# A change to a kernel

A Trainium2 kernel in raw Bass. Each change is traced through the code before it is run; then its result is given, and at the end why.

## The inputs

From the reference program:

~~~python
D_MODEL = 1024
BATCH = 1
SEQ = 256
DEPTH = 2
D_FF = 2816
NORM_EPS = 1e-6
LRU_WIDTH = 512
LRU_HEADS = 8
LRU_HEAD_DIM = LRU_WIDTH // LRU_HEADS
LRU_CONV_WIDTH = 4
LRU_C = 8.0
MLA_HEADS = 8
QK_NOPE_DIM = 64
QK_ROPE_DIM = 32
V_HEAD_DIM = 64
Q_LORA_RANK = 384
KV_LORA_RANK = 256
ROPE_THETA = 10000.0
Q_BLOCK = 128
CONV_CH = 512
CONV_WIDTH = 31
N_BRANCH = 3
IN_A = 2 * LRU_WIDTH
IN_B = Q_LORA_RANK + KV_LORA_RANK + QK_ROPE_DIM
IN_C = 2 * CONV_CH
IN_G = N_BRANCH * D_MODEL
D_IN = IN_A + IN_B + IN_C + IN_G
MAX_POS_OFFSET = 4096
HEAD_DIM = 64
FOX_HEADS = 4
NSA_HEADS = 8
NSA_KV_GROUPS = 2
DIL_HEADS = 4
MIX_WIDTH = (FOX_HEADS + NSA_HEADS + DIL_HEADS) * HEAD_DIM
DIL_PATTERNS = ((128, 1), (512, 4), (2048, 16))
ROPE_THETA_2 = 500000.0
ROPE_DIM = HEAD_DIM // 4
CMP_BLOCK = 32
CMP_STRIDE = 16
CMP_HIDDEN = 4 * HEAD_DIM
SEL_BLOCK = 64
SEL_TOPK = 16
NSA_WINDOW = 512
CONV_WIDTH_2 = 3
RMS_EPS = 1e-6
NEG_INF = -1e30
FORCE_SCORE = 1e9
N_IN = sum(IN_SPLITS)
def setup_inputs(seed=0):
    out = dict(first_inputs(seed))
    for name, value in second_inputs(seed + 1).items():
        if name != "x":
            out[name + "_2"] = value
    return out
def setup_inputs(seed=0):
    import zlib
    import numpy as np
    out = dict(_drawn_inputs(seed))
    spreads = {}
    factors = {'ffn1_norm': 3.328,
     'lru_b_gate': 32.303,
     'q_norm': 8.0,
     'kv_norm': 5.043,
     'conv_ln_g': 2.842,
     'ffn2_norm': 3.959,
     'b_nsa_gate_2': 8.0,
     'cmp_pos_k_2': 4.987,
     'conv_b_2': 4.937,
     'conv_ln_b': 5.925,
     'conv_b_out': 3.657}
    for name, (base, spread) in spreads.items():
        noise = np.random.default_rng([zlib.crc32(name.encode()), seed]).standard_normal(out[name].shape)
        drawn = base * np.exp(spread * noise) if base else spread * noise
        out[name] = __import__('jax').numpy.asarray(drawn.astype(out[name].dtype))
    for name, factor in factors.items():
        out[name] = (out[name] * factor).astype(out[name].dtype)
    return out
~~~

## The kernel

This version passes the check below. Parts that the changes do not touch are left out, as marked.

~~~python
import concourse.bass as bass
from concourse import mybir
from contextlib import ExitStack
import numpy as np
F32 = mybir.dt.float32
F32R = mybir.dt.float32r
I32 = mybir.dt.int32
ACT = mybir.ActivationFunctionType
ALU = mybir.AluOpType
AX = mybir.AxisListType
T = 256
P = 128
# ... lines 13 to 21 left out
AHEAD = 3
# ... lines 23 to 29 left out
UNIT_ORDER1 = ([("pa", i) for i in range(4)]
               + [("pb", 0), ("pb", 1), ("lr", 0), ("pb", 2)]
# ... lines 32 to 35 left out
UNIT_BLOCKS1 = dict(pa=16, pb=16, lr=8, pc=16, uq=12, uk=16, A=12, B=12, C=12, O=16)
# ... lines 37 to 55 left out
def first_steps():
    s = [("pa", i) for i in range(4)] + [("pb", 0), ("pb", 1)]
    s += [("lr", 0), ("lr", 1), ("li", 0), ("li", 1)]
# ... lines 59 to 61 left out
    for u in range(8):
        s.append(("A", u))
# ... lines 64 to 69 left out
    for u in range(8):
        s.append(("B", u))
# ... lines 72 to 75 left out
    return s + [("C", t) for t in range(8)] + [("O", i) for i in range(5)]
# ... lines 77 to 81 left out
FREER = dict(pb="a", pc="v", pa="a", stat_lat="a", uq="v", uk="a", uv="a", lr="a", li="a", S="v", T="a", V="v",
             A="v", C="a", B="v", O="v", stat_mu="v", stat_ln="a", stat="a", up="v", down="v")
# ... lines 84 to 88 left out
        self.freed_until, main, last, self.before = {"a": 0, "v": 0}, 0, {}, {}
        for kind, i in steps:
# ... lines 91 to 123 left out
def used_marks1(mark):
    out = [mark["up0", j] for j in range(FT)]
    out += [mark["down0", t] - 1 + half for t in range(KT) for half in range(2)]
    last = {("lr", 0): ("li", 1), ("uq", 0): ("uq", 1), ("uq", 2): ("uq", 3), ("uk", 0): ("uv", 1)}
# ... lines 128 to 168 left out
FREER2 = dict(f="a", R="v", va="a", vb="a", ca=None, cmp="a", ct="a", c2="a", SC="v", TC="a", cum="v", S="v", T="a", V=None, W="v",
              O="a", stat="a", up="v", down="a")
# ... lines 171 to 193 left out
def build(nc, io):
    with ExitStack() as ctx:
# ... lines 196 to 448 left out
        class Splitter:
            def __init__(self, one, units):
                self.one, self.next, self.units = one, 0, units
            def until(self, s):
                while self.next <= min(s, self.units - 1):
                    self.one(self.next)
                    self.next += 1
# ... lines 456 to 559 left out
        def ffn_act(act, l, w, at, n, split):
# ... lines 561 to 569 left out
            with act.Fori(0, 4) as it:
                for u in range(4):
                    gated(u, it * 4, u % 2, lambda: split_hi(act, st, work, l, at + u + AHEAD, it * 4, it * 2, floor))
            split.next = at + 16 + AHEAD
            for j in range(16, FT):
                gated(j, 0, j % 2, lambda: split.until(at + j + AHEAD))
            base = at + FT + AHEAD
# ... lines 577 to 585 left out
            split.until(base + 2 * 6 + 1)
            residual(6, 0)
            split.until(base + 2 * 7)
            residual(7, 0)
        def ffn_dve(dve, l, w, at, n, split):
# ... lines 591 to 599 left out
            with dve.Fori(0, 4) as it:
                for u in range(4):
                    gated(u, it * 4, u % 2, lambda: split_lo(dve, st, l, at + u + AHEAD, it * 4))
            split.next = at + 16 + AHEAD
            for j in range(16, FT):
                gated(j, 0, j % 2, lambda: split.until(at + j + AHEAD))
            base = at + FT + AHEAD
# ... lines 607 to 616 left out
            split.until(base + 2 * 6 + 1)
            residual(6, 0)
            split.until(base + 2 * 7)
# ... lines 620 to 668 left out
        UNIT_OF = {u: MIX1_AT + n for n, u in enumerate(UNIT_ORDER1)}
        for u, same in ((("lr", 1), ("lr", 0)), (("li", 0), ("lr", 0)), (("li", 1), ("lr", 0)), (("uq", 1), ("uq", 0)),
                        (("uq", 3), ("uq", 2)), (("uk", 1), ("uk", 0)), (("uv", 0), ("uk", 0)), (("uv", 1), ("uk", 0))):
            UNIT_OF[u] = UNIT_OF[same]
        BRANCH_VEC = dict(A=0, C=16, B=8)
        FIRST1 = STEPS1[0]
        O_TILES = [(0, 1), (2, 3), (4, 5), (6,), (7,)]
        def mixer1_pe(pe, l):
            st, work = first, work1
            for kind, i in STEPS1:
                g = (kind, i)
                s = UNIT_OF.get(g)
# ... lines 681 to 691 left out
                    pe.wait_ge(*work.bank_free(l, g))
                    for at, src in parts:
                        n = src.shape[1]
                        for t in range(n):
                            last = pe.matmul(out[:, at:at + T], ones, src[:, t], start=t == 0, stop=t == n - 1)
                    last.then_inc(work.done_sem.sem, 1)
                    continue
                if kind == "S":
                    pe.wait_ge(*q_ready(l, i // 2 + 1))
                    if i == 0:
                        pe.wait_ge(*key_rope_ready(l, 1))
                        pe.wait_ge(*work.taken(l, ("uk", 1)))
                    scores_pe(pe, work, l, g, q1[0:NOPE + ROPE, i], k1[0:NOPE + ROPE, i])
                    continue
                if kind == "T":
                    transpose_pe(pe, work, l, g, probs_ready(l, i + 1), probs1, i % 2)
                    continue
                if kind == "V":
                    pe.wait_ge(*work.taken(l, ("T", 2 * i + 1)))
                    pe.wait_ge(*work.bank_free(l, g))
                    if i == 0:
                        pe.wait_ge(*work.taken(l, ("uv", 1)))
                    for e in range(2):
                        h = 2 * i + e
                        last = values_pe(pe, out[64 * e:64 * e + 64, 0:T],
                                         [v1[:, m, h * VD:(h + 1) * VD] for m in range(2)], probs_t1, e)
                    last.then_inc(work.done_sem.sem, 1)
                    continue
                pe.wait_ge(*st.lo_ready(l, s + 1))
                pe.wait_ge(*work.bank_free(l, g))
                if kind in ("pb", "pc", "pa"):
                    if g == FIRST1:
                        first_products(pe, n1, l, 1, [(out[:, 0:T], s, 0)])
                    for half in range(g == FIRST1, 2):
                        for k in range(KT):
                            last = product(pe, out[:, half * T:half * T + T], s, half * KT + k, h_hi[:, k], h_lo[:, k],
                                           k == 0, k == KT - 1)
                elif kind == "uq":
                    pe.wait_ge(*lat_split(l, 1))
                    for half in range(2):
                        for k in range(3):
                            last = product(pe, out[:, half * T:half * T + T], s, 6 * (i % 2) + 3 * half + k, lat_hi[:, k],
                                           lat_lo[:, k], k == 0, k == 2)
                elif kind == "uk":
                    for half in range(2):
                        for k in range(2):
                            last = product(pe, out[:, half * T:half * T + T], s, 4 * i + 2 * half + k, lat_hi[:, 3 + k],
                                           lat_lo[:, 3 + k], k == 0, k == 1)
                elif kind == "uv":
                    for k in range(2):
                        last = tokens_product(pe, out[:, 0:512], s, 8 * P + 512 * k, 512, lat_hi[:, 3 + k, i * P:(i + 1) * P],
                                              lat_lo[:, 3 + k, i * P:(i + 1) * P], k == 0, k == 1)
                elif kind in ("lr", "li"):
                    pe.wait_ge(*xa_split(l, 1))
                    for half in range(2):
                        t = 2 * i + half
                        last = product(pe, out[:, half * T:half * T + T], s, (4 if kind == "li" else 0) + t, xa_hi[:, t],
                                       xa_lo[:, t], True, True)
                elif kind in ("A", "C", "B"):
                    for k in range(KT):
                        product(pe, out[:, 0:T], s, k, h_hi[:, k], h_lo[:, k], k == 0, k == KT - 1)
                    y_hi, y_lo = dict(A=(ya_hi, ya_lo), B=(o1_hi, o1_lo), C=(cv_hi, cv_lo))[kind]
                    if i == 0:
                        pe.wait_ge(*(ya_split(l, 1) if kind == "A" else cv_split(l, 1) if kind == "C"
                                     else work.taken(l, ("V", 3))))
                    for k in range(4):
                        last = product(pe, out[:, T:2 * T], s, KT + k, y_hi[:, k], y_lo[:, k], k == 0, k == 3)
                elif kind == "O":
                    for half, t in enumerate(O_TILES[i]):
                        for k in range(KT):
                            if t == 0:
                                pe.wait_ge(*m_split(l, k + 1))
                            last = product(pe, out[:, half * T:half * T + T], s, half * KT + k, m_hi[:, k], m_lo[:, k],
                                           k == 0, k == KT - 1)
                last.then_inc(work.done_sem.sem, 1)
        def lam_root_act(act, l):
            act.wait_ge(*lam_ready(l, 1))
            act.activation(derived[:, 28:32], derived[:, 24:28], ACT.Exp, scale=-1.0).then_inc(lam_exp.sem, 1)
        def mixer1_act(act, l, split):
            st, work = first, work1
# ... lines 772 to 778 stand in the diff
                    lam_root_act(act, l)
                if g == ("pb", 0):
                    act.wait_ge(*xa_ready(l, 1))
                    act.activation(xa_hi[:], xa[:], ACT.Copy).then_inc(xa_hi_ready.sem, 1)
                if kind == "pb":
                    act.wait_ge(*work.done(l, g))
                    for half in range(2):
                        t, src = 2 * i + half, out[:, half * T:half * T + T]
                        if t < 5:
                            act.activation(scr[:, t], src, ACT.Square, bias=col("b_pb", t))
                            last = act.activation(lat[:, t], src, ACT.Identity, bias=col("b_pb", t))
                        else:
                            act.activation(key_pe[64:P], src[64:P], ACT.Identity,
                                           bias=col("b_pb", 5, rows=slice(64, P))).then_inc(work.freed_sem(g), 1)
                            last = None
                    if last is not None:
                        last.then_inc(work.freed_sem(g), 1)
                    if i == 1:
                        act.preload_act_table_set(SIGMOID)
                    if i == 2:
                        act.wait_ge(*ratio_ready(l, 1))
                        act.activation(r_g[:], r_g[:], ACT.Exp, scale=0.5).then_inc(root_ready.sem, 1)
                elif kind == "stat_lat":
                    act.wait_ge(*work.done(l, g))
                    act.activation(lat_acc[:, 0:T], out[:, 0:T], ACT.Ln, scale=1.0 / 384, bias=eps_col)
                    act.activation(lat_acc[:, T:2 * T], out[:, T:2 * T], ACT.Ln, scale=1.0 / 256, bias=eps_col)
                    act.drain().then_inc(work.freed_sem(g), 1)
                    act.activation(lat_acc, lat_acc, ACT.Exp, scale=-0.5).then_inc(lat_std.sem, 1)
                    act.wait_ge(*lat_normed(l, 1))
                    act.activation(lat_hi[:], lat[:], ACT.Copy).then_inc(lat_hi_ready.sem, 1)
                    act.wait_ge(*ya_made(l, 1))
                    act.activation(ya_hi[:], xa[:], ACT.Copy).then_inc(ya_hi_ready.sem, 1)
                elif kind == "pc":
                    act.wait_ge(*work.done(l, g))
                    if i >= 2:
                        act.wait_ge(*work.taken(l, ("pc", i - 2)))
                    act.activation(gate[:, i % 2], out[:, T:2 * T], ACT.Sigmoid, bias=col("b_pc", 4 + i)).then_inc(sig_ready.sem, 1)
                elif kind == "pa":
                    act.wait_ge(*work.done(l, g))
                    act.activation(pad_r[:, i, LRU_TAPS - 1:], out[:, 0:T], ACT.Identity, bias=col("b_pa", i))
                    act.activation(gelu[:, i], out[:, T:2 * T], ACT.Gelu_apprx_tanh,
                                   bias=col("b_pa", 4 + i)).then_inc(work.freed_sem(g), 1)
                elif kind == "uq":
                    act.wait_ge(*work.done(l, g))
                    act.activation(q1[0:64, 2 * i:2 * i + 2], out[0:64, :].rearrange("p (h t) -> p h t", h=2),
                                   ACT.Copy).then_inc(q_nope_ready.sem, 1)
                elif kind == "uk":
                    act.wait_ge(*work.done(l, g))
                    for e in range(2):
                        last = act.activation(k1[0:64, 4 * i + e:4 * i + 4:2],
                                              out[64 * e:64 * e + 64, :].rearrange("p (h t) -> p h t", h=2), ACT.Copy)
                    last.then_inc(work.freed_sem(g), 1)
                elif kind == "uv":
                    act.wait_ge(*work.done(l, g))
                    act.activation(v1[:, i], out[:, :], ACT.Copy).then_inc(work.freed_sem(g), 1)
                elif kind in ("lr", "li"):
                    act.wait_ge(*work.done(l, g))
                    into, bias = (r_g, "lru_br") if kind == "lr" else (i_g, "lru_bi")
                    for half in range(2):
                        t = 2 * i + half
                        last = act.activation(into[:, t], out[:, half * T:half * T + T], ACT.Sigmoid, bias=col(bias, t))
                    last.then_inc(work.freed_sem(g), 1)
                    if g == ("li", 1):
                        split.until(UNIT_OF[g] + AHEAD)
                        act.drain()
                        act.wait_ge(*rate_ready(l, 1))
                        for t in range(4):
                            act.activation(a_t[:, t], r_g[:, t], ACT.Exp, scale=derived[:, 32 + t:33 + t])
                        for t in range(4):
                            act.activation(r_g[:, t], r_g[:, t], ACT.Tanh, scale=derived[:, 32 + t:33 + t])
                        act.preload_act_table_set(LOG_EXP)
                        act.drain()
                        act.activation(ratio, r_g[:], ACT.Ln, scale=-2.0, bias=tiny_col)
                        act.drain()
                        act.activation(r_g[:], r_g[:], ACT.Ln, scale=-1.0, bias=ones[:, 0:1]).then_inc(decay_ready.sem, 1)
                elif kind == "S":
                    softmax_act_exp(act, probs1, row1, i % 2, max_ready(l, i + 1), exp_ready)
                    softmax_act_norm(act, probs1, row1, i % 2, sums_ready(l, i + 1), probs_ready)
                elif kind == "T":
                    act.wait_ge(*work.done(l, g))
                    if i >= 2:
                        act.wait_ge(*work.done(l, ("V", i // 2 - 1)))
                    act.activation(probs_t1[:, i % 2, :], out[:, 0:384], ACT.Copy).then_inc(work.freed_sem(g), 1)
                elif kind == "V":
                    act.wait_ge(*work.done(l, g))
                    act.activation(o1_hi[:, i], out[:, 0:T], ACT.Copy).then_inc(o_hi_ready.sem, 1)
                elif kind in ("A", "B", "C"):
                    n = "ABC".index(kind) * KT + i
                    act.wait_ge(*work.done(l, g))
                    if n >= 2:
                        act.wait_ge(*merge_step(l, n - 1))
                    last = act.activation(gate[:, i % 2], out[:, 0:T], ACT.Tanh, scale=0.5,
                                          bias=derived[:, BRANCH_VEC[kind] + i:BRANCH_VEC[kind] + i + 1])
                    if kind == "C":
                        act.activation(y_b[:, i % 2], out[:, T:2 * T], ACT.Identity,
# ... lines 874 to 882 stand in the diff
                    act.activation(std[:], out[:, 0:T], ACT.Ln, scale=1.0 / 512, bias=eps_col)
                    act.drain().then_inc(work.freed_sem(g), 1)
                    act.activation(std[:], std[:], ACT.Exp, scale=-0.5).then_inc(ln_std.sem, 1)
                    act.preload_act_table_set(SILU)
                    act.wait_ge(*ln_made(l, 1))
                    for t in range(4):
                        act.activation(conv[:, t], conv[:, t], ACT.Silu, scale=col("ln_g", t), bias=col("ln_b", t))
                    act.drain()
                    act.activation(cv_hi[:], conv[:], ACT.Copy).then_inc(cv_hi_ready.sem, 1)
                elif kind == "stat_mu":
                    act.wait_ge(*centred(l, 1))
                    act.activation(i_g[:], conv[:], ACT.Square).then_inc(centred_sq.sem, 1)
                elif kind == "O":
                    for t in O_TILES[i]:
                        act.wait_ge(*x_mixed(l, t + 1))
                        square(act, n1, l, KT * 2 + t + 1, x[:, t], t % 2)
        def log1p_series(dve, e, out, s, s2):
            dve.tensor_scalar(s, e, 2.0, None, ALU.add)
            dve.drain()
            dve.reciprocal(s, s)
            dve.drain()
            dve.tensor_tensor(s, s, e, ALU.mult)
            dve.drain()
            dve.tensor_tensor(s2, s, s, ALU.mult)
            dve.drain()
            dve.tensor_scalar(out, s2, 1.0 / 17, None, ALU.mult)
            for n in (15, 13, 11, 9, 7, 5, 3):
                dve.drain()
                dve.scalar_tensor_tensor(out, out, 1.0 / n, s2, ALU.add, ALU.mult)
            dve.drain()
            dve.scalar_tensor_tensor(out, out, 1.0, s, ALU.add, ALU.mult)
            dve.drain()
            dve.tensor_scalar(out, out, 2.0, None, ALU.mult)
            dve.drain()
        TAPS_AT = dict(pc=5, uq=2, uk=3, uv=3, S=2, A=6, B=9)
        def mixer1_dve(dve, l, split):
            st, work = first, work1
            def taps():
                for pair, j in ((pair, j) for pair in range(2) for j in range(CONV_TAPS)):
                    dve.drain()
                    for t in range(2 * pair, 2 * pair + 2):
                        w = col("dw_w", CONV_TAPS * t + j)
                        if j == 0:
                            last = dve.tensor_scalar(conv[:, t], glu[:, t, 0:T], w, col("dw_b", t), ALU.mult, ALU.add)
                        else:
                            last = dve.scalar_tensor_tensor(conv[:, t], glu[:, t, j:j + T], w, conv[:, t], ALU.mult, ALU.add)
                        if j == CONV_TAPS - 1 and t == 3:
                            last.then_inc(conv_ready.sem, 1)
                        yield
            dve.memset(glu[:, :, 0:CONV_TAPS - 1], 0.0)
            dve.memset(pad_r[:, :, 0:LRU_TAPS - 1], 0.0)
            tap = taps()
            def convolve(n):
                for _ in range(n):
                    next(tap, None)
            for kind, i in EVAC1:
                g = (kind, i)
                out = work.out(g)
                if g in UNIT_OF and not (kind == "C" and i >= 6):
                    split.until(UNIT_OF[g] + AHEAD)
                if kind == "pa":
                    if i == 0:
                        lam = vec[:, VEC1["lam"]:VEC1["lam"] + 4]
                        dve.tensor_scalar(derived[:, 36:40], lam, -1.0, None, ALU.mult)
                        dve.drain()
                        dve.tensor_tensor(derived[:, 24:28], derived[:, 36:40], lam, ALU.max).then_inc(lam_ready.sem, 1)
                        dve.tensor_scalar(derived[:, 0:24], vec[:, VEC1["b_gate"]:VEC1["b_gate"] + 24], 0.5, None, ALU.mult)
                    if i == 1:
                        dve.wait_ge(*lam_exp(l, 1))
                        log1p_series(dve, derived[:, 28:32], derived[:, 40:44], derived[:, 44:48], derived[:, 48:52])
                        dve.tensor_scalar(derived[:, 36:40], derived[:, 36:40], 0.0, None, ALU.max)
                        dve.drain()
                        dve.tensor_tensor(derived[:, 40:44], derived[:, 40:44], derived[:, 36:40], ALU.add)
                        dve.drain()
                        dve.tensor_scalar(derived[:, 32:36], derived[:, 40:44], -8.0, None, ALU.mult).then_inc(rate_ready.sem, 1)
                    dve.wait_ge(*work.taken(l, g))
                    for j in range(LRU_TAPS):
                        w = col("lru_w", LRU_TAPS * i + j)
                        if j == 0:
                            dve.tensor_scalar(xa[:, i], pad_r[:, i, 0:T], w, col("lru_b", i), ALU.mult, ALU.add)
                        else:
                            dve.drain()
                            last = dve.scalar_tensor_tensor(xa[:, i], pad_r[:, i, j:j + T], w, xa[:, i], ALU.mult, ALU.add)
                    if i == 3:
                        last.then_inc(xa_ready.sem, 1)
                elif kind == "pb" and i == 0:
                    dve.wait_ge(*xa_hi_ready(l, 1))
                    dve.tensor_tensor(xa_lo[:], xa[:], xa_hi[:].bitcast(F32), ALU.subtract).then_inc(xa_split.sem, 1)
                elif g == ("li", 1):
                    dve.wait_ge(*decay_ready(l, 1))
                    dve.tensor_tensor(r_g[:], ratio, r_g[:], ALU.subtract).then_inc(ratio_ready.sem, 1)
                    dve.tensor_tensor(i_g[:], i_g[:], xa[:], ALU.mult)
                elif kind == "pb" and i == 2:
                    dve.drain()
                    dve.wait_ge(*root_ready(l, 1))
                    dve.tensor_tensor(i_g[:], i_g[:], r_g[:], ALU.mult)
                    dve.drain()
                    for t in range(4):
                        dve.tensor_tensor_scan(xa[:, t], a_t[:, t], i_g[:, t], 0.0, ALU.mult, ALU.add)
                    dve.drain()
                    dve.tensor_tensor(xa[:], xa[:], gelu[:], ALU.mult).then_inc(ya_made.sem, 1)
                elif kind == "stat_lat":
                    dve.wait_ge(*lat_std(l, 1))
                    for t in range(5):
                        gain = col("q_norm", t) if t < 3 else col("kv_norm", t - 3)
                        r = lat_acc[:, 0:T] if t < 3 else lat_acc[:, T:2 * T]
                        last = dve.scalar_tensor_tensor(lat[:, t], lat[:, t], gain, r, ALU.mult, ALU.mult)
                    last.then_inc(lat_normed.sem, 1)
                    dve.wait_ge(*lat_hi_ready(l, 1))
                    dve.tensor_tensor(lat_lo[:], lat[:], lat_hi[:].bitcast(F32), ALU.subtract).then_inc(lat_split.sem, 1)
                    dve.wait_ge(*ya_hi_ready(l, 1))
                    dve.tensor_tensor(ya_lo[:], xa[:], ya_hi[:].bitcast(F32), ALU.subtract).then_inc(ya_split.sem, 1)
                elif kind == "pc":
                    dve.wait_ge(*sig_ready(l, i + 1))
                    dve.scalar_tensor_tensor(glu[:, i, CONV_TAPS - 1:], out[:, 0:T], col("b_pc", i), gate[:, i % 2],
                                             ALU.add, ALU.mult).then_inc(work.freed_sem(g), 1)
                    if i == 1:
                        dve.tensor_tensor(rope_t[64:96, 0, 0:T], key_pe[64:96], trig1[64:96], ALU.mult)
                        dve.tensor_tensor(rope_t[64:96, 1, 0:T], key_pe[96:128], trig1[96:128], ALU.mult).then_inc(key_terms.sem, 1)
                        convolve(TAPS_AT[kind])
                    if i > 1:
                        convolve(TAPS_AT[kind])
                elif kind == "uq":
                    dve.drain()
                    if i == 0:
                        dve.wait_ge(*key_rope_ready(l, 1))
                    dve.wait_ge(*q_nope_ready(l, i + 1))
                    view = out[:, :].rearrange("p (h t) -> p h t", h=2)
                    a, b = (rope_t[64:96, e, :].rearrange("p (h t) -> p h t", h=2) for e in range(2))
                    dve.tensor_tensor(a, view[64:96], trig1[64:96].unsqueeze(1).to_broadcast([32, 2, T]), ALU.mult)
                    dve.tensor_tensor(b, view[96:128], trig1[96:128].unsqueeze(1).to_broadcast([32, 2, T]),
                                      ALU.mult).then_inc(work.freed_sem(g), 1)
                    dve.drain()
                    dve.tensor_tensor(q1[64:96, 2 * i:2 * i + 2], a, b, ALU.add).then_inc(q_ready.sem, 1)
                    convolve(TAPS_AT[kind])
                elif kind in ("uk", "uv"):
                    convolve(TAPS_AT[kind])
                elif kind == "S":
                    if i >= 2:
                        dve.wait_ge(*work.done(l, ("T", i - 2)))
                    softmax_dve_max(dve, work, l, g, MLA_SCALE, causal, probs1, row1, i % 2, max_ready)
                    convolve(TAPS_AT[kind])
                    softmax_dve_sums(dve, row1, i % 2, exp_ready(l, i + 1), sums_ready)
                elif kind == "V":
                    dve.wait_ge(*o_hi_ready(l, i + 1))
# ... lines 1028 to 1037 stand in the diff
                        dve.wait_ge(*work.taken(l, g))
                        dve.scalar_tensor_tensor(sq[:, i % 2], gate[:, i % 2], 1.0, y_b[:, i % 2], ALU.add, ALU.mult)
                    else:
                        dve.wait_ge(*gate_ready(l, KT + i + 1))
                        dve.scalar_tensor_tensor(sq[:, i % 2], gate[:, i % 2], 1.0, out[:, T:2 * T], ALU.add,
                                                 ALU.mult).then_inc(work.freed_sem(g), 1)
                    dve.drain()
                    dve.tensor_tensor(merged[:, i], merged[:, i], sq[:, i % 2], ALU.add).then_inc(merge_step.sem, 1)
                    if kind == "B":
                        convolve(TAPS_AT[kind] if i < MU_AFTER - 1 else 4 * CONV_TAPS)
                        if i == KT - 1:
                            dve.wait_ge(*cv_hi_ready(l, 1))
                            dve.tensor_tensor(cv_lo[:], conv[:], cv_hi[:].bitcast(F32), ALU.subtract).then_inc(cv_split.sem, 1)
                    if kind == "C":
                        dve.wait_ge(*m_hi_ready(l, i + 1))
                        dve.tensor_tensor(m_lo[:, i], merged[:, i], m_hi[:, i].bitcast(F32),
                                          ALU.subtract).then_inc(m_split.sem, 1)
                        split.until(UNIT_OF[g] + AHEAD)
                elif kind == "stat_mu":
                    dve.wait_ge(*work.done(l, g))
                    dve.tensor_scalar(std[:], out[:, 0:T], 1.0 / 512, None, ALU.mult).then_inc(work.freed_sem(g), 1)
                    dve.drain()
                    dve.tensor_tensor(conv[:], conv[:], std[:].unsqueeze(1).to_broadcast([P, 4, T]),
                                      ALU.subtract).then_inc(centred.sem, 1)
                elif kind == "stat_ln":
                    dve.wait_ge(*ln_std(l, 1))
                    dve.tensor_tensor(conv[:], conv[:], std[:].unsqueeze(1).to_broadcast([P, 4, T]),
                                      ALU.mult).then_inc(ln_made.sem, 1)
                elif kind == "O":
                    dve.wait_ge(*work.done(l, g))
                    for half, t in enumerate(O_TILES[i]):
                        last = dve.scalar_tensor_tensor(x[:, t], out[:, half * T:half * T + T], 0.5, x[:, t], ALU.mult,
                                                        ALU.add).then_inc(x_mixed.sem, 1)
                    dve.drain().then_inc(work.freed_sem(g), 1)
        def mixer1_pool(pool, l):
            pool.drain()
            pool.wait_ge(*key_terms(l, 1))
            pool.tensor_tensor(k1[64:96], rope_t[64:96, 0, 0:T].unsqueeze(1).to_broadcast([32, QKV_HEADS, T]),
                               rope_t[64:96, 1, 0:T].unsqueeze(1).to_broadcast([32, QKV_HEADS, T]),
                               ALU.add).then_inc(key_rope_ready.sem, 1)
        def c2(name, n=0, rows=slice(0, P), width=1):
            return const2[rows, CONST2[name] + n:CONST2[name] + n + width]
        def v2(name, n=0, rows=slice(0, P), width=1):
            return vec[rows, bass.ds(n + VEC2[name], width)]
        def head2(n):
            kind, i, e = HEADS2[n]
            rows = slice(64 * e, 64 * e + 64)
            if kind in ("sel", "win"):
                keys, at = (KS, 0) if kind == "sel" else (KW, GROUPS * HD)
                head = i + 4 * e
                values = [v2b[:, m, at + e * HD:at + (e + 1) * HD] for m in range(2)]
                return rows, NQ + i, keys, values, causal, gates2[:, :, 3 * head + (1 if kind == "sel" else 2)]
            head = 2 * i + e
            q, k, at, bias = (FQ, FK, 0, fox_bias[:, head]) if kind == "fox" else (DQ, DK, 256, c2("dil", width=384))
            return rows, q + i, k + i, [v2a[:, m, at + head * HD:at + (head + 1) * HD] for m in range(2)], bias, None
        ROTATED_ORDER = list(ROTATED)
        qk_rot = sq[:].rearrange("p a t -> p (a t)")
        def mixer2_pe(pe, l):
            st, work = second, work2
            for kind, i in STEPS2:
                g = (kind, i)
                out = work.out(g)
                opens = kind not in ("V", "W", "cmp") or (kind != "cmp" and HEADS2[i][2] == 0 and HEADS2[i][0] != "win")
                reads = {"R": [("f", i)], "SC": [("c2", 0)], "ct": [("cmp", 1)], "S": [("f", 5)] if i == 16 else [], "V": [("T", i)],
                         "W": [("T", i)], "O": [last_in_tile(0)] if i == 0 else []}.get(kind, [])
                work.wait_banks_free(pe, l, [g] if opens else [], reads)
                if g in UNIT_OF2:
                    s = UNIT_OF2[g]
                    pe.wait_ge(*st.lo_ready(l, s + 1))
                if g == ("f", 0):
                    first_products(pe, n2, l, 0, [(out[:, 0:T], s, 0)])
                if kind == "f":
                    for half, t in enumerate(F_TILES[i]):
                        for k in range(KT):
                            if (g, half) != (("f", 0), 0):
                                last = product(pe, out[:, half * T:half * T + T], s, half * KT + k, h_hi[:, k], h_lo[:, k],
                                               k == 0, k == KT - 1)
                elif kind == "R":
                    for half, t in enumerate(ROTATED[i]):
                        last = pe.matmul(out[:, half * T:half * T + T], c2("perm", width=P), feat[:, t], start=True, stop=True)
                elif kind in ("va", "vb"):
                    s = UNIT_OF2[kind, 0]
                    pe.wait_ge(*st.lo_ready(l, s + 2))
                    width = 512 if kind == "va" else VB_COLS
                    for k in range(KT):
                        last = tokens_product(pe, out[:, 0:width], s + k // 4, (k % 4) * width, width,
                                              h_hi[:, k, i * P:(i + 1) * P], h_lo[:, k, i * P:(i + 1) * P], k == 0, k == KT - 1)
                elif kind in ("ca", "cmp"):
                    pe.wait_ge(*win_split(l, 1))
                    for j in range(8):
                        at = 512 * i + 32 * (j + 8 * (kind == "cmp"))
                        last = tokens_product(pe, out[:, 0:2 * P], s, 2 * P * j, 2 * P, win_hi[:, at:at + P], win_lo[:, at:at + P],
# ... lines 1130 to 1201 left out
        def mixer2_act(act, l, split):
            st, work = second, work2
            for kind, i in STEPS2:
                g = (kind, i)
                out = work.out(g)
                if g in UNIT_OF2:
                    split.until(UNIT_OF2[g] + AHEAD)
# ... lines 1209 to 1268 left out
        def mixer2_dve(dve, l, split):
# ... lines 1270 to 1272 left out
            for kind, i in STEPS2:
                g = (kind, i)
                out = work.out(g)
                if g in UNIT_OF2:
                    split.until(UNIT_OF2[g] + AHEAD)
# ... lines 1278 to 1385 left out
        def ffn2_act(act, l, split):
# ... lines 1387 to 1404 left out
            for j in range(2):
                gated(j, 0, lambda: split.until(at + j + AHEAD))
            with act.Fori(0, 4) as it:
                for u in range(2, 6):
                    gated(u, it * 4, lambda: split_hi(act, st, work, l, at + u + AHEAD, it * 4, it * 2, floor))
            split.next = at + 18 + AHEAD
            for j in range(18, FT):
                gated(j, 0, lambda: split.until(at + j + AHEAD))
            high_part(FT - 1, 0)
            base = at + FT + AHEAD
# ... lines 1415 to 1425 left out
            split.until(base + 2 * 7)
            output(6, 0)
            output(7, 0)
        def ffn2_dve(dve, l, split):
# ... lines 1430 to 1451 left out
            for j in range(2):
                gated(j, 0, lambda: split.until(at + j + AHEAD))
            with dve.Fori(0, 4) as it:
                for u in range(2, 6):
                    gated(u, it * 4, lambda: split_lo(dve, st, l, at + u + AHEAD, it * 4))
            split.next = at + 18 + AHEAD
            for j in range(18, FT):
                gated(j, 0, lambda: split.until(at + j + AHEAD))
            low_part(FT - 1, 0)
            base = at + FT + AHEAD
# ... lines 1462 to 1465 left out
            split.until(len(st.units) - 1)
# ... lines 1467 to 1545 left out
        def _(act):
# ... lines 1547 to 1554 left out
            with act.Fori(0, DEPTH) as l:
                split = Splitter(one(l), len(UNITS1))
                split.until(0)
# ... lines 1558 to 1560 left out
                split.until(AHEAD - 1)
# ... lines 1562 to 1575 left out
            with act.Fori(0, DEPTH) as l:
                split = Splitter(lambda s: split_hi(act, second, work2, l, s), len(UNITS2))
                squares_of_new(act, l, 0)
                split.until(0)
# ... lines 1580 to 1582 left out
                split.until(AHEAD - 1)
# ... lines 1584 to 1593 left out
        def _(dve):
# ... lines 1595 to 1607 left out
            with dve.Fori(0, DEPTH) as l:
                split = Splitter(one(l), len(UNITS1))
                split.until(0)
                dve.wait_ge(*vec_full(l, 16))
                norm_dve(dve, n1, l, 0, 0, lambda t: col("norm0", t))
                split.until(AHEAD - 1)
# ... lines 1614 to 1624 left out
            with dve.Fori(0, DEPTH) as l:
                split = Splitter(lambda s: split_lo(dve, second, l, s), len(UNITS2))
                split.until(0)
                dve.wait_ge(*vec2_full(l, 16))
                norm_dve(dve, n2, l, 0, 0, lambda t: v2("norm0", t))
                split.until(AHEAD - 1)
# ... lines 1631 to 1668 left out
def mixer1_units(i, l):
# ... lines 1670 to 1685 left out
    branches = dict(A=(0, "lru_w_out"), B=(1, "mla_w_o"), C=(2, "conv_w_out"))
    out = []
    for kind, n in UNIT_ORDER1:
# ... lines 1689 to 1692 left out
        elif kind == "lr":
# ... lines 1694 to 1700 left out
        elif kind in branches:
# ... lines 1702 to 1760 left out
    for kind, n in UNIT_ORDER2:
        if kind == "f":
            out.append(tiles_of(tiles, F_TILES[n]))
        elif kind in ("va", "vb"):
            out.append(unit(tile_blocks((va if kind == "va" else vb)[512 * n:512 * n + 512])))
        elif kind in ("ca", "cmp"):
# ... lines 1767 to 1828 left out
~~~

## The check

Each version is built for the chip and then run in the instruction-level simulator with its race detector on. The run must end, and the outputs must be finite and agree with the reference within bounds. A version can fail by a data race, a semaphore race, a deadlock, NaN or inf, wrong values, a read of memory that it has not written, or a refusal by the build. The simulator fills memory that was never written with NaN and refuses most reads of bytes that still belong to an earlier tile. The race detector takes semaphore waits and drains, with what follows from them, as order. Queue order serves between TensorE's matmuls and transposes, except in the row-tile case below; on another engine it does not order a compute instruction's write after an earlier compute instruction's read, whatever the distance. It also counts as data races, when nothing orders them, two engines on one PSUM bank and 32-partition quadrant, reads included; two matmuls from different row tiles of one tiling mode into one bank and quadrant; and two Pool instructions in which different Q7 cores both read or both write the same 16 partitions, the cores being counted from each operand's start partition. A wait on an engine's compute instruction covers its earlier compute instructions. Most reads of SBUF or PSUM bytes last written under another tensor's name are refused, padding included.

## Change 1, to the kernel above

~~~diff
--- before.py
+++ after.py
@@ -772,7 +772,7 @@
             for kind, i in EVAC1:
                 g = (kind, i)
                 out = work.out(g)
-                late = kind in ("lr", "li") or (kind == "C" and i >= 6)
+                late = kind in ("lr", "li", "A", "B", "C")
                 if g in UNIT_OF and not late:
                     split.until(UNIT_OF[g] + AHEAD)
                 if g == ("pa", 0):
@@ -874,9 +874,9 @@
                                        bias=col("b_pw", i)).then_inc(work.freed_sem(g), 1)
                         act.wait_ge(*merge_step(l, n + 1))
                         act.activation(m_hi[:, i], merged[:, i], ACT.Copy).then_inc(m_hi_ready.sem, 1)
-                        split.until(UNIT_OF[g] + AHEAD)
                     else:
                         last.then_inc(gate_ready.sem, 1)
+                    split.until(UNIT_OF[g] + AHEAD)
                 elif kind == "stat_ln":
                     act.preload_act_table_set(LOG_EXP)
                     act.wait_ge(*work.done(l, g))
@@ -1028,10 +1028,10 @@
                     dve.tensor_tensor(o1_lo[:, i], out[:, 0:T], o1_hi[:, i].bitcast(F32), ALU.subtract).then_inc(work.freed_sem(g), 1)
                 elif kind in ("A", "B", "C"):
                     if kind == "A":
+                        convolve(TAPS_AT[kind])
                         dve.wait_ge(*gate_ready(l, i + 1))
                         dve.scalar_tensor_tensor(merged[:, i], gate[:, i % 2], 1.0, out[:, T:2 * T], ALU.add,
                                                  ALU.mult).then_inc(work.freed_sem(g), 1)
-                        convolve(TAPS_AT[kind])
                         dve.drain().then_inc(merge_step.sem, 1)
                         continue
                     if kind == "C":
~~~

### Trace

1. The hunks in order.
   - ACT `late`: was `("lr", "li")` or C with `i >= 6`; now also every A, B and C. It delays the stage's `split.until`.
   - ACT A/B/C tail: `split.until(UNIT_OF[g] + AHEAD)` moves out of the C arm to after the if/else, so it follows the Tanh and its increment (A, B) or `m_hi` (C).
   - DVE, kind A: `convolve(6)` moves from after the `merged` write to before `dve.wait_ge(*gate_ready(l, i + 1))`. It touches `conv`, `glu`, `merged`, `gate` and `merge_step`.
   - No shape, pool or bank changes.

2. Convolve first. The taps read `glu` and write `conv`; the merge reads `gate` and PSUM and writes `merged`, so the sets are disjoint. Each tap index `j` of a pair opens with `dve.drain()`, so tap order holds. The last write to `merged` is still followed by `dve.drain().then_inc(merge_step.sem, 1)`. Was the removed spacing guarding something? The merge reads `gate[:, i % 2]`, and `gate_ready` covers ACT's write of it. For the slot's reuse, ACT waits `merge_step(l, n - 1)`: at n = 2 that is count 1, posted by the drain after A0's merge. This hunk closes.

3. Which DVE condition pairs with the moved ACT split? It is untouched: `if g in UNIT_OF and not (kind == "C" and i >= 6): split.until(UNIT_OF[g] + AHEAD)`. DVE still splits at the head of A, B and C0..C5, and at the tail only for C6 and C7 (for C0..C5 the tail call finds nothing left).

4. A stage, first trip. Let A0's unit be s. DVE at A0 calls `until(s + 3)`, whose low part needs the high part of s+3. ACT now makes that after `work.done(A0)` and the Tanh; n = 0 has no merge wait. PE can run A0, since unit s was split at least two stages back. ACT posts `gate_ready`, splits s+3, and DVE goes on. Is there a cycle at A3 (n = 3)? ACT waits `merge_step(l, 2)`, posted by DVE in A1, before its A3 head split. No cycle.

5. B stage, middle trip B4: n = 12, and ACT waits for count 11, that is, the merges through B2. DVE at B4's head has already merged B3, and ACT's Tanh does not need DVE's B4 work. The split follows. B7 behaves alike and ends with both Splitters having covered (unit of B7)+3. Stages here are slower but free of a cycle.

6. C0. The step list ends with `[("C", t) for t in range(8)] + [("O", i) ...]`, so C units come after all A and B units. Call C0's unit c. The previous largest target was c-1+3 = c+2, so `next` is c+3 on both engines. O needs five units after C7, so c+3 lies inside `units - 1` and the `min` does not cut it off.

7. ACT at C0 (n = 16): `late` is true, so there is no head split. It waits `merge_step(l, 15)`, which is met, does the Tanh, then the Identity into `y_b` with the freed increment. Next comes `act.wait_ge(*merge_step(l, n + 1))`, count 17, then `m_hi`, and only then `split.until(c + 3)`.

8. DVE at C0: i = 0 < 6, so the head call `split.until(c + 3)` runs before anything else of C0. The merge that posts count 17 is `dve.tensor_tensor(merged[:, i], ...).then_inc(merge_step.sem, 1)`, further down the same step.

9. Does the low split of c+3 depend on ACT's high split? The bodies of `split_lo` and `split_hi` are left out. The printed pieces agree that it does. `split_hi` takes `work`, which carries the release information, while `split_lo(dve, st, l, ...)` takes none and is paired with it unit for unit. Every printed low part has the form value minus hi after a hi-ready wait, such as `xa_lo` after `xa_hi_ready`. A low part computed without that wait would be unordered with ACT's write and would have been a race already.

10. The chain: DVE sits in the low split of c+3 and needs ACT's high part. ACT sits at `merge_step` 17 and needs DVE's C0 merge, which stands behind that low split. Can another engine post either one? `merge_step` is incremented only by the two printed DVE lines, and PE only consumes `lo_ready`. Before the change ACT split c+3 at C0's head, ahead of the merge wait, and used the tail only for C6 and C7, exactly where DVE also postponed. The change breaks that pairing for C0..C5.

11. Weighing. The convolve move and the A and B stages hold. At C0 of the first layer the two in-order queues wait on each other, whatever the timing. Nothing earlier reads or writes different data, so no race or wrong value is met before it. Forecast: the run stops at C0 with ACT and DVE mutually blocked and PE starving behind them.

Verdict before the run: it deadlocks (chance of passing: 3 in 100).

### Result

The version deadlocked.

~~~text
DeadlockException: Deadlock detected!
simulate(): machine quiescent with 7 timeline(s) still parked — deadlock:
  Core 0: ACT waits for DVE, DVE waits for ACT.
  The program has branches, so an instruction said to be still to come may never run.
  Core 0: ACT is stuck at I-7464 (Activation, kernel.py:876): merge_step (Sem155) is 16 and must be >= 17. DVE I-10013 (Drain, just before kernel.py:642) adds 1 on each pass of its loop, and DVE is stuck in that loop at I-10378; 23 more instructions would add to it.
  Core 0: DVE is stuck at I-10378 (TensorTensor, kernel.py:447): hi_ready_1 (Sem105) is 72 and must be >= 73. ACT I-6537 (Activation, kernel.py:443) adds 1 on each pass of its loop, and ACT is stuck in that loop at I-7464; 79 more instructions would add to it.
  Core 0: PL is stuck at I-12066 (EventSemaphore, just before kernel.py:518): sq_ready_1 (Sem115) is 16 and must be >= 18. ACT I-6845 (Activation, kernel.py:514) adds 1 on each pass of its loop, and ACT is stuck in that loop at I-7464; 15 more instructions would add to it.
  Core 0: PE is stuck at I-3296 (RegisterAlu, just before kernel.py:459): lo_ready_1 (Sem106) is 192 and must be >= 193. DVE I-9345 (TensorTensor, kernel.py:447) adds 1 on each pass of its loop, and DVE is stuck in that loop at I-10378; 79 more instructions would add to it.
  Core 0: SP is stuck at I-12257 (FusedRegOps, just before kernel.py:435): lo_ready_1 (Sem106) is 192 and must be >= 193. DVE I-9345 (TensorTensor, kernel.py:447) adds 1 on each pass of its loop, and DVE is stuck in that loop at I-10378; 79 more instructions would add 
~~~

## Trying a fix

Step 10 found this cycle. ACT's `merge_step` wait (16, needs 17) is its C0 wait for count `n + 1`. DVE's `hi_ready_1` wait (72, needs 73) is its head split. `split.until` must precede ACT's wait for C0..C5, where DVE splits first.

~~~diff
--- before.py
+++ after.py
@@ -873,4 +873,6 @@
                         act.activation(y_b[:, i % 2], out[:, T:2 * T], ACT.Identity,
                                        bias=col("b_pw", i)).then_inc(work.freed_sem(g), 1)
+                        if i < 6:
+                            split.until(UNIT_OF[g] + AHEAD)
                         act.wait_ge(*merge_step(l, n + 1))
                         act.activation(m_hi[:, i], merged[:, i], ACT.Copy).then_inc(m_hi_ready.sem, 1)
~~~

For C0..C5 ACT now makes the high part after the Tanh and Identity, which need only PE's product and merges from earlier steps. DVE's head split can then finish, and its merge posts the awaited count. C6 and C7 keep the tail split that matches DVE's. The tail call finds nothing left for C0..C5. The remaining risk is a left-out release wait in `split_hi`, or a later fault hidden so far; both seem small. Chance of passing: 93 in 100.

The patched version passed the check.

The run confirms that the high part of C0..C5 can come after the Tanh and Identity; it shows nothing of a chip, where the patched version was not run. The patch cures the cycle and gives up the place behind `m_hi` for C0..C5 alone. The cause's "must precede" holds only with DVE's head split kept: DVE's C arm already ends with `split.until(UNIT_OF[g] + AHEAD)`, so postponing DVE's head call is another place to mend.

## Why change 1 failed

Two in-order queues block when the increment that each one waits for stands behind the other's own unmet wait; the rule comes from the code's waits. In the passing kernel ACT split at the head of C0..C5, and both engines postponed only C6 and C7 of the C stages. A chip would be harmed too (not run): the Trainium skill's page on debugging hangs lists an unsatisfiable set of semaphore waits as a cause.

The trace in hindsight. The forecast was right, by the true cause. Steps 7, 8 and 10 decided it and hold. The recounts hold: n = 16 at C0, count 11 at B4 (eight A merges plus B0..B2), count 1 at n = 2.

Step 9 inferred the wait inside `split_lo` from printed siblings, because that body is left out; DVE's stop on `hi_ready_1` settles it. Steps 4 and 6 rest on a unit order that is partly left out. The run got past A and B with the count at 16, which settles steps 4 and 5 in the simulator for the first layer. The convolve move of step 2 also stands in the patched version, which passed, as do the late A and B splits.

To carry over. When a shared look-ahead call is moved on one engine past a wait for the other engine's work, compare where the other engine makes its matching call, kind by kind and index by index, against the increment that this wait needs.
